# A change to a kernel

A Trainium2 kernel in raw Bass. Each change is traced through the code before it is run; then its result is given, and at the end why.

## The inputs

From the reference program:

~~~python
D_MODEL = 1024
BATCH = 1
SEQ = 256
DEPTH = 2
N_MIXERS = 2
N_A_LAYERS = (DEPTH + 1) // 2
N_B_LAYERS = DEPTH // 2
S5_WIDTH = D_MODEL // 2
S5_GROUP = 16
S5_GROUPS = S5_WIDTH // S5_GROUP
S5_STATE = 64
DT_MIN = 0.001
DT_MAX = 0.1
SB_HEAD_DIM = 64
SB_HEADS = D_MODEL // SB_HEAD_DIM
Q_BLOCK = 128
D_FF = 7 * D_MODEL // 2
N_EXPERTS = 8
TOP_K = 2
NORM_EPS = 1e-6
kernel_name = "hybrid_s5_stickbreaking_moe_sandwich_adaln"
_drawn_inputs = setup_inputs
def setup_inputs(seed: int = 0) -> dict:
    key = jax.random.key(seed)
    ks = jax.random.split(key, 24)
    f32 = jnp.float32
    def nrm(k, shape, std):
        return std * jax.random.normal(k, shape, f32)
    d, w, g, p, hh = D_MODEL, S5_WIDTH, S5_GROUPS, S5_STATE, S5_GROUP
    return {
        "x": nrm(ks[0], (BATCH, SEQ, d), 1.0),
        "c": nrm(ks[1], (BATCH, d), 1.0),
        "ada_w": nrm(ks[2], (DEPTH, d, 6 * d), d ** -0.5),
        "ada_b": nrm(ks[3], (DEPTH, 6 * d), 0.02),
        "norm_g": 1.0 + nrm(ks[4], (DEPTH, 4, d), 0.02),
        "s5_w_in": nrm(ks[5], (N_A_LAYERS, d, w), d ** -0.5),
        "s5_lambda_re": -0.5 + nrm(ks[6], (N_A_LAYERS, g, p), 0.01),
        "s5_lambda_im": math.pi * jnp.arange(p, dtype=f32) + nrm(ks[7], (N_A_LAYERS, g, p), 0.01),
        "s5_b_re": nrm(ks[8], (N_A_LAYERS, g, p, hh), (2.0 * hh) ** -0.5),
        "s5_b_im": nrm(ks[9], (N_A_LAYERS, g, p, hh), (2.0 * hh) ** -0.5),
        "s5_c_re": nrm(ks[10], (N_A_LAYERS, g, hh, p), 0.5 ** 0.5),
        "s5_c_im": nrm(ks[11], (N_A_LAYERS, g, hh, p), 0.5 ** 0.5),
        "s5_d": nrm(ks[12], (N_A_LAYERS, g, hh), 1.0),
        "s5_log_step": jax.random.uniform(ks[13], (N_A_LAYERS, g), f32,
                                          math.log(DT_MIN), math.log(DT_MAX)),
        "s5_w_out": nrm(ks[14], (N_A_LAYERS, w, 2 * d), w ** -0.5),
        "sb_w_qkv": nrm(ks[15], (N_B_LAYERS, d, 3 * d), d ** -0.5),
        "sb_w_out": nrm(ks[16], (N_B_LAYERS, d, d), d ** -0.5),
        "ffn_w_gate_up": nrm(ks[17], (N_A_LAYERS, d, 2 * D_FF), d ** -0.5),
        "ffn_w_down": nrm(ks[18], (N_A_LAYERS, D_FF, d), D_FF ** -0.5),
        "moe_w_router": nrm(ks[19], (N_B_LAYERS, d, N_EXPERTS), d ** -0.5),
        "moe_b_router": nrm(ks[20], (N_B_LAYERS, N_EXPERTS), 0.01),
        "moe_w_gate_up": nrm(ks[21], (N_B_LAYERS, N_EXPERTS, d, 2 * D_FF), d ** -0.5),
        "moe_w_down": nrm(ks[22], (N_B_LAYERS, N_EXPERTS, D_FF, d), D_FF ** -0.5),
    }
def setup_inputs(seed=0):
    import zlib
    import numpy as np
    out = dict(_drawn_inputs(seed))
    spreads = {}
    factors = {}
    for name, (base, spread) in spreads.items():
        noise = np.random.default_rng([zlib.crc32(name.encode()), seed]).standard_normal(out[name].shape)
        drawn = base * np.exp(spread * noise) if base else spread * noise
        out[name] = __import__('jax').numpy.asarray(drawn.astype(out[name].dtype))
    for name, factor in factors.items():
        out[name] = (out[name] * factor).astype(out[name].dtype)
    return out
~~~

## The kernel

This version passes the check below. Parts that the changes do not touch are left out, as marked.

~~~python
import math
from contextlib import ExitStack
import concourse.bass as bass
from concourse import mybir
F32 = mybir.dt.float32
F32R = mybir.dt.float32r
I32 = mybir.dt.int32
U32 = mybir.dt.uint32
ALU = mybir.AluOpType
ACT = mybir.ActivationFunctionType
AX = mybir.AxisListType
P = 128
D = 1024
KD = D // P
SEQ = 256
TT = SEQ // P
W5 = D // 2
NBLK = W5 // P
HG = 16
NS = 64
TPB = 4
NT = NBLK * TPB
HEADS = 16
DH = 64
FF = 7 * D // 2
FB = FF // 512
NE = 8
EPS = 1e-6
ROOT_D = 32.0
assert ROOT_D ** 2 == D
MODS = 12
RING = 7
GRAN = 4096
ARENA = 13580
MAGIC = 12582912.0
TWO_PI = 2 * math.pi
SIN_SCALE = TWO_PI * (1 - 2e-7)
G_BANK, U_BANK, T_BANK, S_BANK, Y_BANK = 0, 1, 2, 3, 4
TAIL = 32
TAIL_GATE, TAIL_UP, TAIL_T = 0, 128, 256
PER_EXPERT = 3 * FB
PER_PAIR = 2 * PER_EXPERT
# ... lines 43 to 55 stand in the diff
def gate_at(f):
    return 0 if f == 0 else 3 * f - 1
def up_at(f):
    return gate_at(f) + 1
def down_at(f):
    return 3 * f + 4 if f < FB - 1 else PER_EXPERT - 1
ADA_PLACES = ((0, 1, 2, 3, 7, 8, 9, 10, 13, 14, 15, 16), (18, 19, 20, 21, 42, 43, 44, 45, 54, 55, 56, 57))
N_WIN = 4
WOUT_PLACES = (11, 12)
N_FFN0 = 17
N_FFN = 21
N_QKV = 46
N_SBOUT = 52
N_MOE = 58
def pair_place(what, f):
    return N_MOE + PAIR_AT[(what, f)]
def pair_turn(p, what, f):
    return p * (PER_PAIR // RING) + pair_place(what, f) // RING
CHUNK = 4
NC = SEQ // CHUNK
assert PER_EXPERT % RING == 0
def ada_place(layer, r):
    return ADA_PLACES[layer][r]
def ff_place(g):
    return N_FFN + g if g else N_FFN0
def program(nc, x, c, ada_w, ada_b, norm_g, s5_w_in, s5_lambda_re, s5_lambda_im, s5_b_re, s5_b_im,
            s5_c_re, s5_c_im, s5_d, s5_log_step, s5_w_out, sb_w_qkv, sb_w_out, ffn_w_gate_up,
            ffn_w_down, moe_w_router, moe_b_router, moe_w_gate_up, moe_w_down, out):
    ctx = ExitStack()
    with ctx:
        def sb(name, shape, dt=F32):
            return ctx.enter_context(nc.sbuf_tensor(name, shape, dt))
        def sem(name):
            return ctx.enter_context(nc.semaphore(name))
        ps = ctx.enter_context(nc.psum_tensor("ps", [P, 8, 512], F32))
        x_sb = sb("x_sb", [P, TT, D])
        hn = sb("hn", [P, TT, D])
        ident = sb("ident", [P, P])
        ones = sb("ones", [P, P])
        tri = sb("tri", [P, 2 * P])
        incl, strict = tri[:, 0:P], tri[:, P:2 * P]
        pairs = sb("pairs", [P, 2])
        steps = sb("steps", [P, SEQ])
# ... lines 99 to 194 left out
        xe2 = a_sb.rearrange("p (k n) -> p k n", n=W2)
        sg2 = c32[:, :, :].rearrange("p a b -> p (a b)")
        aT2 = tri[:, :].rearrange("p (j n) -> p j n", n=W2)
        gw_flat, ysb_flat = gw.rearrange("p a b -> p (a b)"), ysb.rearrange("p a b -> p (a b)")
        scT2 = gw_flat[:, 0:SEQ]
        g2 = gw_flat[:, SEQ:SEQ + TT * W2].rearrange("p (t n) -> p t n", n=W2)
# ... lines 201 to 214 left out
        x_new, ys_done, yw_done, diag_done, gg_ps = sem("x_new"), sem("ys_done"), sem("yw_done"), sem("diag_done"), sem("gg_ps")
# ... lines 216 to 238 left out
        weighted_done, xe_dve = sem("weighted_done"), sem("xe_dve")
        pick_done, onehot_done, xe_ps, xe_act, st_ps, st_done = (
            sem("pick_done"), sem("onehot_done"), sem("xe_ps"), sem("xe_act"), sem("st_ps"), sem("st_done"))
# ... lines 242 to 317 left out
        def expert_pairs(eng, p):
# ... lines 319 to 321 left out
            def by_kind(wide, light):
                with eng.If(kind > 1):
                    with eng.If(kind > 2):
                        light()
                    with eng.Else():
                        wide(False, W2)
                with eng.Else():
                    with eng.If(kind > 0):
                        wide(True, W2)
# ... lines 331 to 335 left out
        def main_granule(n):
            f, i = divmod(n, 3)
            return ("ag", "au", "ad")[i], f
# ... lines 339 to 348 left out
        def _(sp):
# ... lines 350 to 407 left out
            def pair_weights(p, at_first):
                ea = sp.value_load(turn_i[0:1, bass.ds(p, 1)], min_val=0, max_val=NE - 1)
                eb = sp.value_load(turn_i[0:1, bass.ds(p + PAIRS, 1)], min_val=0, max_val=NE - 1)
# ... lines 411 to 414 left out
            with sp.If(paired(sp) > 0):
                pair_weights(0, AHEAD)
                with sp.Fori(1, PAIRS) as p:
# ... lines 418 to 493 left out
        def _(act):
# ... lines 495 to 735 left out
            def gathered_out(e, skipped=False):
# ... lines 737 to 742 left out
                ins.then_inc(xe_act, 1)
# ... lines 744 to 747 left out
                ins.then_inc(xe_act, 1)
            gathered_out(0)
            act.wait_ge(route_done, 1)
            def pair_out(p, light):
                wait_used2(act, p, "ad", FB - 1)
# ... lines 753 to 757 left out
            def silu_second(p, b, width):
                wait_used2(act, p, "bg", b)
                if b:
                    act.wait_ge(n_tr, p * FB + b)
                act.activation(sg2[:, 0:4 * width], ps[:, T_BANK, 0:4 * width], ACT.Silu).then_inc(n_silu, 1)
            def turned_second(p, b, width):
                act.wait_ge(n_tr, p * FB + b + 1)
                dst, src = turned2(T_BANK, aT2, width)
                act.activation(dst, src, ACT.Copy).then_inc(n_aT, 1)
            def pair_wide(p, tails, split, tail, width):
                def w_round(h):
                    n, half = divmod(h, 2)
                    wait_landed2(act, p, *main_granule(n))
                    if h >= 3:
                        before, part_h = divmod(h - 3, 2)
                        if part_h:
                            wait_used2(act, p, *main_granule(before))
                        else:
                            act.wait_ge(h0_read, split * PER_EXPERT + before + 1)
                    act.activation(half3(h).bitcast(F32R), ff_half(gran(pair_place(*main_granule(n))), half), ACT.Copy
                                   ).then_inc(whi_done, 1)
                def silu_main(f):
                    wait_used2(act, p, "ag", f)
                    if f:
                        act.wait_ge(m_tr, p * FB + f)
                    act.activation(sg[:, :], ps[:, G_BANK, :], ACT.Silu).then_inc(m_silu, 1)
                def silu_tail(f):
                    if tail and f < FB:
                        act.wait_ge(t_gate, tails + f + 1)
                        if f:
                            act.wait_ge(t_tr, tails + f)
                        act.activation(sgt[:, :], ps[:, S_BANK, TAIL_GATE:TAIL_GATE + P], ACT.Silu).then_inc(t_silu, 1)
                def turned_tail(f):
                    if tail:
                        act.wait_ge(t_tr, tails + f + 1)
                        act.activation(atT[:, f % 2], ps[:, S_BANK, TAIL_T:TAIL_T + P].rearrange("p (r n) -> p r n", n=TAIL),
                                       ACT.Copy).then_inc(t_aT, 1)
                for half in range(2):
                    act.wait_ge(xe_act, 2 * p + 2)
                    act.wait_ge(xe_dve, p + 1)
                    act.activation(x3_hi[:, 4 * half:4 * half + 4, :].bitcast(F32R), xe[:, 4 * half:4 * half + 4, :],
                                   ACT.Copy).then_inc(xhi_done, 1)
                w_round(0)
                silu_tail(0)
                w_round(1)
                w_round(2)
                for f in range(FB):
                    n = 3 * f
                    w_round(2 * n + 3)
# ... lines 807 to 814 stand in the diff
                                   ).then_inc(a3_done, 1)
# ... lines 816 to 825 stand in the diff
                def silu_first(f):
                    wait_used2(act, p, "ag", f)
                    if f:
                        act.wait_ge(m_tr, p * FB + f)
                    act.activation(sg[:, 0:4 * W2], ps[:, G_BANK, 0:4 * W2], ACT.Silu).then_inc(m_silu, 1)
# ... lines 831 to 851 stand in the diff
                    by_kind(lambda tail, width: pair_wide(p, tails, split, tail, width), lambda: pair_light(p))
            with act.Else():
                with nc.Fori(0, NE, engines=[act.engine], hint_back_edge=True) as e:
                    tails, split, by_kind = expert_counts(act, e)
                    moe_turn = lambda g: e * (PER_EXPERT // RING) + (N_MOE + g) // RING
                    def results_out(passes):
                        wait_used(act, N_MOE + PER_EXPERT - 1, moe_turn(PER_EXPERT - 1))
                        for ch in passes:
                            ins = act.activation(ysb[:, ch, 0:512], ps[:, Y_BANK + 2 * ch, :], ACT.Copy)
                        ins.then_inc(ysb_act, 1)
                    def narrow(passes):
                        if len(passes) == 2:
                            act.wait_ge(xe1_ps, e + 1)
                            for k in range(KD):
                                ins = act.activation(xe1[:, k, :], ps[:, G_BANK + k // 4, P * (k % 4):P * (k % 4) + P],
                                                     ACT.Identity, bias=shift_col(3, k), scale=scale_c[:, 3, k:k + 1])
                            ins.then_inc(xe1_done, 1)
                        def silu_item(f, ch, width):
                            if ch:
                                act.wait_ge(t_gate, tails + f + 1)
                                if f:
                                    act.wait_ge(m_act, e * FB + f)
                                act.activation(sg[:, 0:4 * width], ps[:, G_BANK, 0:4 * width], ACT.Silu).then_inc(t_silu, 1)
                            else:
                                wait_used(act, N_MOE + gate_at(f), moe_turn(gate_at(f)))
                                if len(passes) == 2:
                                    act.wait_ge(t_act, tails + f + 1)
                                elif f:
                                    act.wait_ge(m_act, e * FB + f)
                                act.activation(sg[:, 0:4 * width], ps[:, G_BANK, 0:4 * width], ACT.Silu).then_inc(m_silu, 1)
                        def turned_item(f, ch, width):
                            shares = P // width
                            if ch:
                                act.wait_ge(t_tr, tails + f + 1)
                            else:
                                act.wait_ge(m_tr, e * FB + f + 1)
                            src = ps[:, T_BANK, 0:4 * width].rearrange("p (c r n) -> p r c n", r=shares, n=width)
                            dst = aT[:, ch].rearrange("p (r c) n -> p r c n", r=shares)[:, :, :, 0:width]
                            act.activation(dst, src, ACT.Copy).then_inc(t_aT if ch else m_aT, 1)
                        for f in range(FB + 1):
                            for ch, width in passes:
                                if f < FB:
                                    silu_item(f, ch, width)
# ... lines 895 to 898 left out
                    def whole(tail):
# ... lines 900 to 934 left out
                        for half in range(2):
                            act.wait_ge(xe_act, 2 * e + 2)
                            act.wait_ge(xe_dve, e + 1)
# ... lines 938 to 962 left out
        def _(dve):
# ... lines 964 to 1377 left out
            half_n = slice(0, PAIRS)
            step(dve.memset(couples, 0.0))
            step(dve.tensor_scalar(late[:, half_n], kinds[:, half_n], 1.0, -1.0, ALU.max, ALU.mult))
            link(stt(late[:, PAIRS:], kinds[:, PAIRS:], 0.5, two[:, half_n], ALU.is_lt, ALU.mult))
            step(stt(couples[:, half_n], late[:, half_n], 4.0, late[:, PAIRS:], ALU.add, ALU.subtract))
# ... lines 1383 to 1390 left out
            def gathered_out(e):
# ... lines 1392 to 1395 left out
                ins.then_inc(xe_dve, 1)
# ... lines 1397 to 1400 left out
                dve.wait_ge(sc_done, 4 * e + i + 1)
                dve.tensor_tensor(m, m, ps[:, Y_BANK + i, :], ALU.add).then_inc(sc_done, 1)
            gathered_out(0)
            def pair_selection(p):
                second = dve.value_load(turn_i[0:1, bass.ds(p + PAIRS, 1)], min_val=0, max_val=NE - 1)
                dve.tensor_copy(pick2, rcol[:, bass.ds(second, 1), :]).then_inc(pick2_done, 1)
                dve.wait_ge(pick2_done, p + 1)
                for tt in range(TT):
                    dve.tensor_scalar(g2[:, tt], steps[:, 0:W2], pick2[:, 0, tt:tt + 1], None, ALU.is_equal
                                      ).then_inc(onehot2_done, 1)
            def next_selection(p):
                first = dve.value_load(turn_i[0:1, bass.ds(p + 1, 1)], min_val=0, max_val=NE - 1)
                one_hot(p + 1, first)
            def second_out(p):
                dve.wait_ge(xe2_ps, p + 1)
                dve.tensor_tensor(xe2, ps[:, T_BANK, :].rearrange("p (k n) -> p k n", n=W2),
                                  scale_c[:, 3, :].unsqueeze(2).to_broadcast([P, KD, W2]), ALU.mult
                                  ).then_inc(xe2_scaled, 1)
                dve.wait_ge(xe2_scaled, p + 1)
                dve.tensor_tensor(xe2, xe2, mods(3, 0).unsqueeze(2).to_broadcast([P, KD, W2]), ALU.add
                                  ).then_inc(xe2_done, 1)
            def weigh_pair(p, first, width):
                dve.wait_ge(sc_ps, 4 * (p + PAIRS) + 4)
                for tt in range(TT):
                    for at, numbers in first:
                        dve.tensor_scalar(gw2[:, tt, at:at + numbers.shape[-1]], numbers, pick[:, 0, tt:tt + 1],
                                          pick[:, 0, 2 + tt:3 + tt], ALU.is_equal, ALU.mult)
                    dve.tensor_scalar(gw2[:, tt, 2 * P:3 * P], slots[:, 0 if width == TAIL else 1, 0:P],
                                      pick2[:, 0, tt:tt + 1], pick2[:, 0, 2 + tt:3 + tt], ALU.is_equal, ALU.mult
                                      ).then_inc(weighted_done, 1)
            def keep_pair_weights(p):
                dve.wait_ge(st_ps, 2 * p + 1)
                dve.tensor_copy(scT.rearrange("p a b -> p (a b)"), ps[:, U_BANK, :]).then_inc(st_done, 1)
                dve.wait_ge(st_ps, 2 * p + 2)
                dve.tensor_copy(scT2, ps[:, T_BANK, 0:SEQ]).then_inc(st_done, 1)
            def product_second(p, b, width):
                dve.wait_ge(n_silu, p * FB + b + 1)
                wait_used2(dve, p, "bu", b)
                dve.tensor_tensor(sg2[:, 0:4 * width], sg2[:, 0:4 * width], ps[:, T_BANK, 4 * W2:4 * W2 + 4 * width],
                                  ALU.mult).then_inc(n_act, 1)
            def pair_end(p, width, light):
                next_selection(p)
                if not light:
# ... lines 1444 to 1450 stand in the diff
                def w_rest(h):
                    n, half = divmod(h, 2)
                    what, f = main_granule(n)
                    place = pair_place(what, f)
                    dve.wait_ge(whi_done, (split + 1) * (2 * PER_EXPERT) + h + 1)
                    if tail:
                        dve.wait_ge({"ag": t_gate, "au": t_up, "ad": t_down}[what], tails + f + 1)
                    dve.tensor_tensor(ff_half(ring_lo[place % RING][:, :], half).bitcast(F32R),
                                      ff_half(gran(place), half), half3(h), ALU.subtract).then_inc(wlo_done, 1)
                def product_main(f):
                    dve.wait_ge(m_silu, p * FB + f + 1)
                    wait_used2(dve, p, "au", f)
                    dve.tensor_tensor(sg, sg, ps[:, U_BANK, :], ALU.mult).then_inc(m_act, 1)
                def product_tail(f):
                    if tail:
                        dve.wait_ge(t_silu, tails + f + 1)
                        dve.wait_ge(t_up, tails + f + 1)
                        dve.tensor_tensor(sgt, sgt, ps[:, S_BANK, TAIL_UP:TAIL_UP + P], ALU.mult).then_inc(t_act, 1)
                pair_selection(p)
                for half in range(2):
                    k = slice(4 * half, 4 * half + 4)
                    dve.wait_ge(xhi_done, split * 2 + 2 + half + 1)
                    dve.tensor_tensor(x3_lo[:, k, :].bitcast(F32R), xe[:, k, :], x3_hi[:, k, :], ALU.subtract
                                      ).then_inc(xlo_done, 1)
                w_rest(0)
                product_tail(0)
                w_rest(1)
                second_out(p)
                weigh_pair(p, ((0, slots[:, 2, :]),), width)
                for f in range(FB):
                    n = 3 * f
                    if f:
                        product_tail(f)
                    w_rest(2 * n + 2)
                    if f == 0:
                        for i in range(4):
                            add_scattered(p + PAIRS, i)
                    w_rest(2 * n + 3)
                    if f == 0:
                        keep_pair_weights(p)
# ... lines 1491 to 1498 stand in the diff
                    if f < FB - 1:
                        w_rest(2 * n + 6)
                        w_rest(2 * n + 7)
                pair_end(p, width, False)
            def pair_light(p):
                def product_first(f):
                    dve.wait_ge(m_silu, p * FB + f + 1)
                    wait_used2(dve, p, "au", f)
                    dve.tensor_tensor(sg[:, 0:4 * W2], sg[:, 0:4 * W2], ps[:, U_BANK, 0:4 * W2], ALU.mult
                                      ).then_inc(m_act, 1)
                pair_selection(p)
                second_out(p)
                weigh_pair(p, ((0, slots[:, 1, P:2 * P]), (P, slots[:, 1, 0:P])), W2)
                for i in range(4):
                    add_scattered(p + PAIRS, i)
# ... lines 1514 to 1521 stand in the diff
                with nc.Fori(0, PAIRS, engines=[dve.engine], hint_back_edge=True) as p:
                    tails, split, by_kind = expert_pairs(dve, p)
                    by_kind(lambda tail, width: pair_wide(p, tails, split, tail, width), lambda: pair_light(p))
            with dve.Else():
                with nc.Fori(0, NE, engines=[dve.engine], hint_back_edge=True) as e:
                    tails, split, by_kind = expert_counts(dve, e)
                    moe_turn = lambda g: e * (PER_EXPERT // RING) + (N_MOE + g) // RING
                    def next_one_hot(e):
                        expert = dve.value_load(turn_i[0:1, bass.ds(e + 1, 1)], min_val=0, max_val=NE)
                        one_hot(e + 1, expert)
                    def weigh(numbers):
                        for tt in range(TT):
                            dve.tensor_scalar(gw[:, tt], numbers, pick[:, 0, tt:tt + 1], pick[:, 0, 2 + tt:3 + tt],
                                              ALU.is_equal, ALU.mult).then_inc(weighted_done, 1)
                    def keep_weights():
                        dve.wait_ge(st_ps, e + 1)
                        dve.wait_ge(sc_ps, 4 * e + 4)
                        dve.tensor_copy(scT.rearrange("p a b -> p (a b)"), ps[:, T_BANK, :]).then_inc(st_done, 1)
                    def results_out(passes):
                        wait_used(dve, N_MOE + PER_EXPERT - 1, moe_turn(PER_EXPERT - 1))
                        for ch in passes:
                            ins = dve.tensor_copy(ysb[:, ch, 512:D], ps[:, Y_BANK + 2 * ch + 1, :])
                        ins.then_inc(ysb_dve, 1)
                    def narrow(passes):
                        weigh(steps[:, :] if len(passes) == 2 else slots[:, 0 if passes[0][1] == 32 else 1])
                        for i in range(4):
                            add_scattered(e, i)
                        keep_weights()
                        def product_item(f, ch, width):
                            if ch:
                                dve.wait_ge(t_silu, tails + f + 1)
                                dve.wait_ge(t_up, tails + f + 1)
                                if f:
                                    dve.wait_ge(t_tr, tails + f)
                                dve.tensor_tensor(a_sb1[:, 0:4 * width], sg[:, 0:4 * width], ps[:, U_BANK, 0:4 * width],
                                                  ALU.mult).then_inc(t_act, 1)
                            else:
                                dve.wait_ge(m_silu, e * FB + f + 1)
                                wait_used(dve, N_MOE + up_at(f), moe_turn(up_at(f)))
                                if f:
                                    dve.wait_ge(m_tr, e * FB + f)
                                dve.tensor_tensor(a_sb[:, 0:4 * width], sg[:, 0:4 * width], ps[:, U_BANK, 0:4 * width],
                                                  ALU.mult).then_inc(m_act, 1)
# ... lines 1565 to 1644 left out
        def _(pe):
# ... lines 1646 to 2022 left out
            def gather_second(p):
                pe.wait_ge(onehot2_done, 2 * p + 2)
                for k in range(KD):
                    for tt in range(TT):
                        ins = pe.matmul(ps[:, T_BANK, W2 * k:W2 * k + W2], hn[:, tt, P * k:P * k + P], g2[:, tt, :],
# ... lines 2028 to 2046 left out
                    tokens_t = slice(P * tt, P * tt + P)
                    pe.matmul(ps[:, Y_BANK + i, :], scT[:, 0, tokens_t], ysb4[:, h, :], start=True, stop=False)
                    pe.matmul(ps[:, Y_BANK + i, :], scT[rows_h, 1, tokens_t], ysb4[rows_h, 2, :], start=False, stop=False)
                    pe.matmul(ps[:, Y_BANK + i, :], scT2[rows_h, tokens_t], ysb4[rows_h, 3, :], start=False, stop=True
                              ).then_inc(sc_ps, 1)
            def shared(dst, x, weights, width):
                shares, cols = P // width, 4 * width
                for k in range(KD):
                    for r in range(shares):
                        ins = pe.matmul(dst[width * r:width * r + width, 0:cols], x[:, k, 0:width],
                                        weights[:, k, cols * r:cols * r + cols], start=k == 0, stop=k == KD - 1,
                                        tile_position=(0, width * r))
                return ins
            def shared_down(bank, a, weights, width, first, last):
                shares = P // width
                step_j = shares // 2
                for i in range(4 // step_j):
                    for r in range(shares):
                        h, j = r // step_j, step_j * i + r % step_j
                        ins = pe.matmul(ps[width * r:width * r + width, bank, :], a[:, j, 0:width],
                                        weights[:, j, 512 * h:512 * h + 512], start=first and i == 0,
                                        stop=last and i == 4 // step_j - 1, tile_position=(0, width * r))
                return ins
            def turn_light(bank, a, width):
                for c in range(4 * width // P):
                    ins = pe.transpose(ps[:, bank, P * c:P * c + P], a[:, P * c:P * c + P], ident[:, :])
                return ins
            def second_in(p, what, b, width):
                n = pair_place(what, b)
                wait_landed2(pe, p, what, b)
                if what == "bu":
                    pe.wait_ge(n_silu, p * FB + b + 1)
                elif b:
                    pe.wait_ge(n_aT, p * FB + b)
                else:
                    pe.wait_ge(st_done, 2 * p + 3)
                at = 4 * W2 if what == "bu" else 0
                shared(ps[:, T_BANK, at:at + 4 * W2], xe2, gran8(n), width).then_inc(used[n % RING], 1)
            def second_turn(p, b, width):
                pe.wait_ge(n_act, p * FB + b + 1)
                turn_light(T_BANK, sg2, width).then_inc(n_tr, 1)
            def second_down(p, b, width):
                n = pair_place("bd", b)
                wait_landed2(pe, p, "bd", b)
# ... lines 2091 to 2102 stand in the diff
                    if not tail or f == FB:
                        return
                    n = pair_place(what, f)
                    wait_landed2(pe, p, what, f)
                    if at == TAIL_UP:
                        pe.wait_ge(t_silu, tails + f + 1)
                    elif f:
                        pe.wait_ge(t_aT, tails + f)
                    shared(ps[:, S_BANK, at:at + P], xt, gran8(n), TAIL).then_inc(done, 1)
                def tail_turn(f):
                    if tail:
                        pe.wait_ge(t_act, tails + f + 1)
                        pe.transpose(ps[:, S_BANK, TAIL_T:TAIL_T + P], sgt, ident[:, :]).then_inc(t_tr, 1)
                def tail_down(f):
                    if not tail:
                        return
                    n = pair_place("ad", f)
                    wait_landed2(pe, p, "ad", f)
                    pe.wait_ge(t_aT, tails + f + 1)
                    if f == 0:
                        pe.wait_ge(sc_done, 4 * (p + PAIRS) + 8)
                    shared_down(Y_BANK + 2, atT[:, f % 2], gran4(n), TAIL, f == 0, f == FB - 1).then_inc(t_down, 1)
                def halves(n, half, cols):
                    pe.wait_ge(wlo_done, (split + 1) * (2 * PER_EXPERT) + 2 * n + half + 1)
                    low = ff_half(ring_lo[pair_place(*main_granule(n)) % RING][:, :], half)
                    return [w.rearrange("p (k n) -> p k n", n=cols) for w in (half3(2 * n + half), low)]
                def done_half(ins, n, half):
                    ins.then_inc(used[pair_place(*main_granule(n)) % RING] if half else h0_read, 1)
                def main_in(n, bank):
                    for half in range(2):
                        if n == 0:
                            pe.wait_ge(xlo_done, split * 2 + 2 + half + 1)
                        hi, low = halves(n, half, 512)
                        for i in range(KD // 2):
                            k = KD // 2 * half + i
                            ins = split_product(ps[:, bank, :], (x3_hi[:, k, :], x3_lo[:, k, :]),
                                                (hi[:, i, :], low[:, i, :]), k == 0, k == KD - 1)
                        done_half(ins, n, half)
                def main_gate(f):
                    if f:
                        pe.wait_ge(m_aT, p * FB + f)
                    main_in(3 * f, G_BANK)
                def main_up(f):
                    if f:
                        pe.wait_ge(m_act, p * FB + f)
                    else:
                        pe.wait_ge(st_done, 2 * p + 2)
                    main_in(3 * f + 1, U_BANK)
                def main_turn(f):
                    pe.wait_ge(m_act, p * FB + f + 1)
                    for c in range(4):
                        ins = pe.transpose(ps[:, G_BANK, P * c:P * c + P], sg[:, P * c:P * c + P], ident[:, :])
                    ins.then_inc(m_tr, 1)
                def main_down(f):
                    pe.wait_ge(m_aT, p * FB + f + 1)
                    if f == 0:
                        pe.wait_ge(sc_done, 4 * (p + PAIRS) + 8)
                    for half in range(2):
                        hi, low = halves(3 * f + 2, half, D)
                        for i in range(2):
                            j = 2 * half + i
                            for h in range(2):
                                c = slice(512 * h, 512 * h + 512)
                                ins = split_product(ps[:, Y_BANK + h, :], (a3_hi[:, j, :], a3_lo[:, j, :]),
                                                    (hi[:, i, c], low[:, i, c]), f == 0 and j == 0,
                                                    f == FB - 1 and j == 3)
                        done_half(ins, 3 * f + 2, half)
                pe.wait_ge(xe_act, 2 * p + 2)
                pe.wait_ge(xe_dve, p + 1)
                tail_in("ag", 0, TAIL_GATE, t_gate)
                gather_second(p)
                for f in range(FB):
# ... lines 2175 to 2195 stand in the diff
                    n = pair_place(what, f)
                    wait_landed2(pe, p, what, f)
                    bank = G_BANK if what == "ag" else U_BANK
                    if f:
                        pe.wait_ge(m_aT if what == "ag" else m_act, p * FB + f)
                    elif what == "au":
                        pe.wait_ge(st_done, 2 * p + 2)
                    shared(ps[:, bank, :], xe, gran8(n), W2).then_inc(used[n % RING], 1)
                def first_turn(f):
                    pe.wait_ge(m_act, p * FB + f + 1)
                    turn_light(G_BANK, sg, W2).then_inc(m_tr, 1)
                def first_down(f):
                    n = pair_place("ad", f)
                    wait_landed2(pe, p, "ad", f)
                    pe.wait_ge(m_aT, p * FB + f + 1)
                    if f == 0:
                        pe.wait_ge(sc_done, 4 * (p + PAIRS) + 8)
                    shared_down(Y_BANK + 2, aT[:, 0], gran4(n), W2, f == 0, f == FB - 1).then_inc(used[n % RING], 1)
                pe.wait_ge(xe_act, 2 * p + 2)
                pe.wait_ge(xe_dve, p + 1)
                first_in("ag", 0)
                gather_second(p)
# ... lines 2218 to 2235 stand in the diff
                with nc.Fori(0, PAIRS, engines=[pe.engine], hint_back_edge=True) as p:
# ... lines 2237 to 2242 stand in the diff
                    moe_turn = lambda g: e * (PER_EXPERT // RING) + (N_MOE + g) // RING
                    def scatter_weights():
                        pe.wait_ge(weighted_done, 2 * e + 2)
                        for ch in range(2):
                            for tt in range(TT):
                                ins = pe.transpose(ps[:, T_BANK, 256 * ch + P * tt:256 * ch + P * tt + P],
                                                   gw[:, tt, P * ch:P * ch + P], ident[:, :])
                        ins.then_inc(st_ps, 1)
                    def narrow(passes):
                        scatter_weights()
                        pe.wait_ge(xe_act, 2 * e + 2)
                        pe.wait_ge(xe_dve, e + 1)
                        if len(passes) == 2:
                            for k in range(KD):
                                for tt in range(TT):
                                    ins = pe.matmul(ps[:, G_BANK + k // 4, P * (k % 4):P * (k % 4) + P],
                                                    hn[:, tt, P * k:P * k + P], g1[:, tt, P:2 * P],
                                                    start=tt == 0, stop=tt == TT - 1)
                            ins.then_inc(xe1_ps, 1)
                            pe.wait_ge(xe1_done, e + 1)
                        def place(width, r):
                            return {} if width == P else dict(tile_position=(0, width * r))
                        def product(bank, ch, weights, width):
                            shares = P // width
                            cols = 4 * width
                            x = xe1 if ch else xe
                            for k in range(KD):
                                for r in range(shares):
                                    ins = pe.matmul(ps[width * r:width * r + width, bank, 0:cols], x[:, k, 0:width],
                                                    weights[:, k, cols * r:cols * r + cols], start=k == 0, stop=k == KD - 1,
                                                    **place(width, r))
                            return ins
                        def wait_last(done_m, done_t, f, ch):
                            if len(passes) == 2 and not ch:
                                pe.wait_ge(done_t, tails + f + 1)
                            elif f:
                                pe.wait_ge(done_m, e * FB + f)
                        def gate_product(f, ch, width):
                            n = N_MOE + gate_at(f)
                            wait_landed(pe, n, moe_turn(gate_at(f)))
                            wait_last(m_silu, t_silu, f, ch)
                            product(G_BANK, ch, gran8(n), width).then_inc(t_gate if ch else used[n % RING], 1)
                        def up_product(f, ch, width):
# ... lines 2286 to 2338 left out
                    def whole(tail):
# ... lines 2340 to 2428 left out
                        pe.wait_ge(xe_act, 2 * e + 2)
                        pe.wait_ge(xe_dve, e + 1)
# ... lines 2431 to 2467 left out
~~~

## The check

Each version is built for the chip and then run in the instruction-level simulator with its race detector on. The run must end, and the outputs must be finite and agree with the reference within bounds. A version can fail by a data race, a semaphore race, a deadlock, NaN or inf, wrong values, a read of memory that it has not written, or a refusal by the build. The simulator fills memory that was never written with NaN and refuses most reads of bytes that still belong to an earlier tile.

## Change 1, to the kernel above

~~~diff
--- before.py
+++ after.py
@@ -43,13 +43,13 @@
 PAIRS = NE // 2
 W2 = 64
 def pair_order():
-    order = [("ag", 0), ("au", 0), ("ag", 1), ("au", 1), ("ad", 0), ("bg", 0), ("ad", 1), ("bu", 0), ("ag", 2)]
-    for f in range(2, FB):
-        order += [("au", f), ("bg", f - 1), ("ad", f), ("bu", f - 1)]
-        if f < FB - 1:
-            order += [("ag", f + 1)]
-        order += [("bd", f - 2)]
-    return order + [("bg", FB - 1), ("bu", FB - 1), ("bd", FB - 2), ("bd", FB - 1)]
+    order = [("ag", 0), ("au", 0), ("ag", 1), ("au", 1), ("ad", 0), ("bg", 0), ("bu", 0), ("bd", 0)]
+    for f in range(1, FB):
+        order += [("au", f)] if f > 1 else []
+        order += [("bg", f), ("ad", f), ("bu", f)]
+        order += [("ag", f + 1)] if f < FB - 1 else []
+        order += [("bd", f)]
+    return order
 PAIR_AT = {item: i for i, item in enumerate(pair_order())}
 assert len(PAIR_AT) == PER_PAIR
 AHEAD = 5
@@ -807,8 +807,7 @@
                     silu_main(f)
                     turned_tail(f)
                     w_round(2 * n + 4)
-                    if f:
-                        silu_second(p, f - 1, width)
+                    silu_second(p, f, width)
                     w_round(2 * n + 5)
                     act.wait_ge(m_tr, p * FB + f + 1)
                     act.activation(a3_hi[:, :, :].rearrange("p k n -> p (k n)").bitcast(F32R), ps[:, G_BANK, :], ACT.Copy
@@ -816,10 +815,9 @@
                     if f < FB - 1:
                         w_round(2 * n + 6)
                         silu_tail(f + 1)
+                    turned_second(p, f, width)
+                    if f < FB - 1:
                         w_round(2 * n + 7)
-                    if f:
-                        turned_second(p, f - 1, width)
-                    if f < FB - 1:
                         w_round(2 * n + 8)
                 pair_end(p, width, False)
             def pair_light(p):
@@ -831,21 +829,17 @@
                 act.wait_ge(xe_act, 2 * p + 2)
                 silu_first(0)
                 for f in range(FB):
-                    if f:
-                        silu_second(p, f - 1, W2)
+                    silu_second(p, f, W2)
                     act.wait_ge(m_tr, p * FB + f + 1)
                     dst, src = turned2(G_BANK, aT[:, 0], W2)
                     act.activation(dst, src, ACT.Copy).then_inc(m_aT, 1)
+                    turned_second(p, f, W2)
                     if f < FB - 1:
                         silu_first(f + 1)
-                    if f:
-                        turned_second(p, f - 1, W2)
                 pair_end(p, W2, True)
             def pair_end(p, width, light):
                 pair_out(p, light)
-                silu_second(p, FB - 1, width)
                 gathered_out(p + 1)
-                turned_second(p, FB - 1, width)
             with act.If(paired(act) > 0):
                 with nc.Fori(0, PAIRS, engines=[act.engine], hint_back_edge=True) as p:
                     tails, split, by_kind = expert_pairs(act, p)
@@ -1444,7 +1438,6 @@
                     wait_used2(dve, p, "ad", FB - 1)
                     dve.tensor_copy(ysb4[:, 1, :], ps[:, Y_BANK + 1, :])
                 gathered_out(p + 1)
-                product_second(p, FB - 1, width)
                 wait_used2(dve, p, "bd", FB - 1)
                 dve.tensor_copy(ysb4[:, 3, :], ps[:, Y_BANK + 3, :]).then_inc(ysb_dve, 1)
             def pair_wide(p, tails, split, tail, width):
@@ -1491,8 +1484,7 @@
                     w_rest(2 * n + 4)
                     product_main(f)
                     w_rest(2 * n + 5)
-                    if f:
-                        product_second(p, f - 1, width)
+                    product_second(p, f, width)
                     dve.wait_ge(a3_done, split * FB + f + 1)
                     dve.tensor_tensor(a3_lo[:, :, :].rearrange("p k n -> p (k n)").bitcast(F32R), ps[:, G_BANK, :],
                                       a3_hi[:, :, :].rearrange("p k n -> p (k n)"), ALU.subtract).then_inc(m_aT, 1)
@@ -1514,8 +1506,7 @@
                 keep_pair_weights(p)
                 for f in range(FB):
                     product_first(f)
-                    if f:
-                        product_second(p, f - 1, W2)
+                    product_second(p, f, W2)
                 pair_end(p, W2, True)
             with dve.If(paired(dve) > 0):
                 dve.memset(rt[:, 0, 72:73], 0.0).then_inc(sc_done, 4 * PAIRS)
@@ -2091,12 +2082,7 @@
                 pe.wait_ge(n_aT, p * FB + b + 1)
                 shared_down(Y_BANK + 3, aT2, gran4(n), width, b == 0, b == FB - 1).then_inc(used[n % RING], 1)
             def pair_end(p, width):
-                second_in(p, "bg", FB - 1, width)
                 gather(p + 1)
-                second_in(p, "bu", FB - 1, width)
-                second_down(p, FB - 2, width)
-                second_turn(p, FB - 1, width)
-                second_down(p, FB - 1, width)
             def pair_wide(p, tails, split, tail, width):
                 place = lambda r: dict(tile_position=(0, TAIL * r))
                 def tail_in(what, f, at, done):
@@ -2175,21 +2161,17 @@
                     tail_in("au", f, TAIL_UP, t_up)
                     main_gate(f)
                     tail_turn(f)
-                    if f:
-                        second_in(p, "bg", f - 1, width)
-                    else:
+                    if f == 0:
                         pair_weights(p)
+                    second_in(p, "bg", f, width)
                     tail_down(f)
                     main_up(f)
-                    if f:
-                        second_in(p, "bu", f - 1, width)
+                    second_in(p, "bu", f, width)
                     main_turn(f)
                     tail_in("ag", f + 1, TAIL_GATE, t_gate)
-                    if f > 1:
-                        second_down(p, f - 2, width)
+                    second_turn(p, f, width)
                     main_down(f)
-                    if f:
-                        second_turn(p, f - 1, width)
+                    second_down(p, f, width)
                 pair_end(p, width)
             def pair_light(p):
                 def first_in(what, f):
@@ -2218,18 +2200,14 @@
                 pair_weights(p)
                 for f in range(FB):
                     first_in("au", f)
-                    if f:
-                        second_in(p, "bg", f - 1, W2)
+                    second_in(p, "bg", f, W2)
                     first_turn(f)
-                    if f:
-                        second_in(p, "bu", f - 1, W2)
+                    second_in(p, "bu", f, W2)
                     first_down(f)
+                    second_turn(p, f, W2)
                     if f < FB - 1:
                         first_in("ag", f + 1)
-                    if f > 1:
-                        second_down(p, f - 2, W2)
-                    if f:
-                        second_turn(p, f - 1, W2)
+                    second_down(p, f, W2)
                 pair_end(p, W2)
             with pe.If(paired(pe) > 0):
                 pe.transpose(ps[:, T_BANK, 0:P], ident[:, :], ident[:, :]).then_inc(sc_ps, 4 * PAIRS)
@@ -2237,6 +2215,8 @@
                     tails, split, by_kind = expert_pairs(pe, p)
                     by_kind(lambda tail, width: pair_wide(p, tails, split, tail, width), lambda: pair_light(p))
                     scatter_pair(p)
+                pe.wait_ge(xe_act, 2 * PAIRS + 2)
+                pe.wait_ge(xe_dve, PAIRS + 1)
             with pe.Else():
                 with nc.Fori(0, NE, engines=[pe.engine], hint_back_edge=True) as e:
                     tails, split, by_kind = expert_counts(pe, e)
~~~

### Trace

1. The hunks, in order.
- `pair_order`: the place of each granule in the 7-slot ring. `bu0` and `bd0` move forward, and each `b` item sits beside its own f.
- ACT `pair_wide`: `silu_second(p, f)` and `turned_second(p, f)` replace f-1, and the turn precedes `w_round(2n+7)`. Touches T_BANK, `sg2`, `aT2`, `n_silu`, `n_aT`.
- ACT `pair_light` and `pair_end`: the same shift, with the trailing second steps gone.
- DVE `pair_end`, `pair_wide`, `pair_light`: `product_second(p, f)`, `n_act`.
- PE `pair_end`: keeps only `gather(p + 1)`.
- PE `pair_wide`, `pair_light`: order bg, bu, turn, down of f inside trip f. T_BANK, Y_BANK+3.
- PE after the loop: waits on `xe_act` and `xe_dve`.

2. Item count. Places 0..7 hold ag0 au0 ag1 au1 ad0 bg0 bu0 bd0. Trip 1 adds bg1 ad1 bu1 ag2 bd1 (8..12). Trips 2..5 add six each (13..36): au, bg, ad, bu, next ag, bd. Trip 6 adds au bg ad bu bd (37..41). The total is 42 = `PER_PAIR`, all distinct, so the assert holds. Places 0..4, the `AHEAD = 5` items, are unchanged.

3. Can ring order deadlock? Place n reuses the slot of n-7, assuming the loader issues in order (its body is left out).
- bd0 (7) needs ag0, released by `main_gate(0)`. bg1 (8) needs au0, released by `main_up(0)`, which needs only bg0 and, with a tail, ad0, both loaded.
- ad1 (9) needs ag1, released by `main_gate(1)`. That follows `second_down(0)`, whose bd0 is place 7, and a tail read of au1, place 3. No cycle.
- bu1 (10) needs au1, released by `main_up(1)`. That stands before `second_in bu 1`, and the earlier steps need ad1 (9) and bg1 (8).
- ag2 (11) needs ad0, bd1 (12) needs bg0, au2 (13) needs bu0: all of trip 0.
- Middle, f = 3: au3 (19) needs bd1, bg3 needs au2, ad3 needs bg2, bu3 needs ad2, ag4 needs bu2, bd3 (24) needs ag3, released early in trip 3. ag4 precedes bd3, so the tail's early read of ag4 is served.
- Next pair: 42 needs ag6 (35), 43 bd5, 44 au6, 45 bg6, 46 ad6, 47 bu6, 48 bd6, 49 the new ag0. Each is released by work already possible. The loading order closes.

4. Do the engines wait in a circle in the wide path? Trip 0:
- PE: tail au0, gate, tail turn, `pair_weights`, bg0. bg0 waits `st_done` 2p+3, met by DVE `keep_pair_weights` after `w_rest(3)`. That needs `w_round(3)`, which waits the first-half read of ag0, already issued. With a tail, it needs `t_up`, also earlier.
- ACT: `w_round(4)` waits used ag0; `silu_second(0)` waits used bg0; then `w_round(5)` waits h0_read of au0 from `main_up(0)`, which needs rounds 2 and 3 only.
- DVE: `w_rest(4)` with a tail waits `t_down`, from `tail_down(0)` before `main_up(0)`. `product_main`, `w_rest(5)`, `product_second(0)` follow; bu0 needs `n_silu` 1, already reachable.
- PE then does `main_turn`, tail ag1, and `second_turn(0)` on `n_act`. ACT reaches `turned_second(0)` after a3_hi, `w_round(6)` and `silu_tail(1)`; none needs `main_down(0)`. Only afterwards does `w_round(7)` wait for the first-half read of ad0.
That last placement is what keeps the shift live: had the turn followed round 7 it would still run, since `main_down` precedes `second_down`. Trip 3 repeats with +18 rounds. Trip 6 skips rounds 6..8 but still calls `turned_second`.

5. Light path. ACT: `silu_second(f)`, `m_aT`, `n_aT`, `silu_first(f+1)`. PE: au, bg, first turn, bu, ad, second turn, next ag, bd. DVE gives `m_act` then `n_act`. bd waits `n_aT`, which ACT reaches before needing the next ag. No loop of waits.

6. Does T_BANK see two engines together? bg(b) waits `n_aT` p*7+b, after the last ACT read; the up part was read before `n_act`, which precedes that turn. bu waits `n_silu`, so the silu read has ended. The transpose waits `n_act`, so the DVE read has ended. The next pair's `gather_second` follows `second_down(6)`, which waited `n_aT`. For b = 0 the weights in T_BANK are drained by `st_done`; that this value includes the second copy rests on a base of one set in omitted lines, as the wait itself is unaltered. No collision.

7. Single buffers `sg2` and `aT2`. `silu_second(b)` waits `n_tr` b before overwriting `sg2`. For b = 0 it waits used bg0, behind the former pair's `second_turn(6)`; the Trainium skill says matmuls complete in program order. `turned_second(b)` waits `n_tr` b+1, whose transpose follows `second_down(b-1)` on PE, so `aT2` has been read.

8. Is Y_BANK+3 free when written at trip 0 instead of trip 2? `main_down(0)` or `first_down(0)` waits `sc_done` 4*(p+PAIRS)+8 just before `second_down(0)`, covering all four scatter adds. `start` is b == 0, `stop` b == 6. At the end, DVE reads bank +1 and PE may write +3, a different bank; DVE reads +3 after used bd6.

9. Is xe2 ready one trip earlier? `second_out` on DVE precedes `weigh_pair`, whose increments PE's `pair_weights` needs before bg0. The wait on `xe2_done` itself lies in omitted lines; bg0 remains after that call, so its ordering survives.

10. What did removing the tail of `pair_end` take away? Formerly `n_aT` for b = 6 came after ACT's `gathered_out(p + 1)`, tying PE to that read. Within the loop, the next pair starts with `xe_act` 2(p+1)+2 and `xe_dve` p+2. After the last pair, gather(4) produces 2*4+2 = 10 and 4+1 = 5, exactly the two added waits. `scatter_pair` writes Y banks only. Before `gather`, G and U are drained: `m_aT` and `m_act` of trip 6 were waited by the main or first half. The lost ordering is restored.

11. Weighing: the riskiest access is the earlier reuse of T_BANK and `aT2` inside the same trip, closed by `n_silu`, `n_act`, `n_tr` and `n_aT` in turn. Arithmetic is the same in the same order. The forecast is a pass; the remaining doubt lies in aliases and bodies left out.

Verdict before the run: it passes the check (chance of passing: 85 in 100).

### Result

The version passed the check. It also gave the right result on a Trainium2 chip.

## Why change 1 passed

A near version failed with a data race:

~~~text
PsumBankConflict: PSUM bank conflict (core 0): PE WRITE(ps) and the earlier Activation READ(ps) both use PSUM bank 3, partitions 0-31, and nothing orders them: the earlier instruction is Activation instruction #568 and engine PE is only synchronized with Activation instructions through #556.
Prior Instruction I-1788 : ACT Activation out=[dt.float32@arena_set+5344:[[13580, 128], [1, 32]]] in=[dt.float32@ps_set+1760:[[4096, 128], [1, 32]], dt.float32@modc_set+79:[[96, 128], [1, 1]], dt.float32@scale_c_set+31:[[32, 128], [1, 1]], 0] func=ActivationFunctionType.Identity  update:S[xe_act]++1
[cut]
~~~

From that version to this one:

~~~diff
--- before.py
+++ after.py
@@ -2216,4 +2216,6 @@
                     by_kind(lambda tail, width: pair_wide(p, tails, split, tail, width), lambda: pair_light(p))
                     scatter_pair(p)
+                pe.wait_ge(xe_act, 2 * PAIRS + 2)
+                pe.wait_ge(xe_dve, PAIRS + 1)
             with pe.Else():
                 with nc.Fori(0, NE, engines=[pe.engine], hint_back_edge=True) as e:
~~~

The easiest place to break was the end of the last pair. PE `pair_end` now ends with `gather(p + 1)`. Before, `second_down(p, FB - 1, width)` followed it and waited `n_aT`; ACT raised that count in `turned_second(p, FB - 1, width)`, after `gathered_out(p + 1)`. DVE was tied likewise, through `product_second` and `n_act`. Those waits also proved to PE that the PSUM reads of the gathered rows had ended.

Inside the loop the next pair's `pe.wait_ge(xe_act, 2 * p + 2)` and `pe.wait_ge(xe_dve, p + 1)` do that work. After the last pair no next pair exists. The near version's message names an ACT Identity read of bank 3 that raises `xe_act`, and a later PE write to that bank with nothing ordering them. By its form the read is likely the last `gathered_out`; the PE write is in lines left out, likely after the loop.

The only differing lines are `pe.wait_ge(xe_act, 2 * PAIRS + 2)` and `pe.wait_ge(xe_dve, PAIRS + 1)`. With `PAIRS` 4 they ask for 10 and 5: all five calls, at two ACT and one DVE increment each. The deciding rule, in the message and the Trainium skill's PSUM page, is that TensorE and ScalarE must not use one bank and quadrant unordered.

The trace in hindsight. The forecast was right. Step 10 decided it: it found the ordering lost with the removed tail, and closed it with the two added waits, 10 and 5. Step 4 is false where it says of the turn before `w_round(2n+7)`: "That last placement is what keeps the shift live". With the turn after that round, the round waits only for the first-half read of ad0 in `main_down(0)`, which PE issues before `second_down(0)`, so it would still run. Step 10's list of gather banks as G and U was a guess at left-out lines; the message shows bank 3 also read. Steps 6 and 9 rested partly on left-out lines (the `st_done` base and the `xe2_done` wait). The simulator and chip passes leave no sign of a fault there.

To carry over. When work after a PSUM-filling step is moved ahead of it, check which waits in the moved work also proved that the other engines had read those banks, and trace the last loop trip, where no next trip repeats the wait.
